# A change to a kernel

A Trainium2 kernel in raw Bass. Each change is traced through the code before it is run; then its result is given, and at the end why.

## The inputs

From the reference program:

~~~python
D_MODEL = 1024
BATCH = 1
SEQ = 256
DEPTH = 2
N_META = 16
N_HEADS = 16
N_KV_HEADS = 4
HEAD_DIM = 64
GROUP = N_HEADS // N_KV_HEADS
WINDOW = 128
BLOCK = 128
ATTN_SCALE = 1.0 / math.sqrt(HEAD_DIM)
Q_DIM = N_HEADS * HEAD_DIM
KV_DIM = N_KV_HEADS * HEAD_DIM
QKV_DIM = Q_DIM + 2 * KV_DIM
NEG_INF = -1e30
NUM_BUCKETS = 32
MAX_EXACT = NUM_BUCKETS // 2
MAX_DISTANCE = 128
RWKV_HEAD = 64
RWKV_HEADS = D_MODEL // RWKV_HEAD
D_DECAY_LORA = 64
D_AAA_LORA = 64
D_GATE_LORA = 160
GN_EPS = 64e-5
D_FF = int(round(8 * D_MODEL / 3 / 256)) * 256
N_EXPERTS = 8
TOP_K = 2
D_FF_EXPERT = 7 * D_MODEL // 2
ALPHA = (2 * DEPTH) ** 0.25
BETA = (8 * DEPTH) ** -0.25
LN_EPS = 1e-5
N_ATTN = (DEPTH + 1) // 2
N_RWKV = DEPTH // 2
kernel_name = "hybrid_swa_sink_rwkv7_moe_deepnorm"
~~~

The reference program's inputs, by name, type and shape:

~~~text
x: float32 [1, 256, 1024]
meta_tokens: float32 [16, 1024]
rel_bias: float32 [32, 16]
ln_mix_g: float32 [2, 1024]
ln_mix_b: float32 [2, 1024]
ln_ffn_g: float32 [2, 1024]
ln_ffn_b: float32 [2, 1024]
attn_w_qkv: float32 [1, 1024, 1536]
attn_b_qkv: float32 [1, 1536]
attn_sinks: float32 [1, 16]
attn_w_o: float32 [1, 1024, 1024]
rwkv_mu: float32 [1, 6, 1024]
rwkv_w0: float32 [1, 1024]
rwkv_w1: float32 [1, 1024, 64]
rwkv_w2: float32 [1, 64, 1024]
rwkv_a0: float32 [1, 1024]
rwkv_a1: float32 [1, 1024, 64]
rwkv_a2: float32 [1, 64, 1024]
rwkv_g1: float32 [1, 1024, 160]
rwkv_g2: float32 [1, 160, 1024]
rwkv_k_k: float32 [1, 1024]
rwkv_k_a: float32 [1, 1024]
rwkv_r_k: float32 [1, 16, 64]
rwkv_w_rkv: float32 [1, 3, 1024, 1024]
rwkv_lnx_g: float32 [1, 1024]
rwkv_lnx_b: float32 [1, 1024]
rwkv_w_o: float32 [1, 1024, 1024]
ffn_w_gu: float32 [1, 1024, 5632]
ffn_w_down: float32 [1, 2816, 1024]
moe_router: float32 [1, 1024, 8]
moe_w_gu: float32 [1, 8, 1024, 7168]
moe_w_down: float32 [1, 8, 3584, 1024]
~~~

## The kernel

This version passes the check below. Parts that the changes do not touch are left out, as marked.

~~~python
from contextlib import ExitStack
import numpy as np
import concourse.bass as bass
from concourse import mybir
from concourse.alu_op_type import AluOpType as ALU
F32, I32 = mybir.dt.float32, mybir.dt.int32
F32R = mybir.dt.float32r
ACT = mybir.ActivationFunctionType
AX = mybir.AxisListType
P = 128
D = 1024
KC = D // P
N_META, SEQ = 16, 256
T = N_META + SEQ
HEADS, KV_HEADS, HD = 16, 4, 64
WINDOW = 128
D_FF, D_FFE, EXPERTS = 2816, 3584, 8
FT, FTE = D_FF // P, D_FFE // P
ALPHA = 4 ** 0.25
LN_EPS, GN_EPS = 1e-5, 64e-5
DECAY = float(np.exp(-0.5))
NEG = -1e30
TILES = 16
SLOTS = 7
SL_K, SL_V, SL_Q, SL_WO = 0, 1, 2, 6
SL_GU = SL_WO + 4
SL_DN = SL_GU + FT
SL_RKV = SL_DN + FT * KC // TILES
SL_O2 = SL_RKV + 12
SL_MOE = SL_O2 + 4
SL_EXPERT = FTE + FTE * KC // TILES
N_SLABS = SL_MOE + EXPERTS * SL_EXPERT
Q_TILES = [(0, 96, 96), (96, 96, 192), (192, 80, 224)]
KEYS = [[(0, 0, N_META), (1, N_META, 96)], [(0, 0, N_META), (1, N_META, 192)], [(0, 0, N_META), (1, 64, T)]]
KN_AT = [0, 97, 290]
KN_ALL = 515
KN_MAX = 225
V_TILES = [[(0, 96)], [(0, 128), (1, 64)], [(2, 128), (3, 96)]]
V_ROWS = [(2, 0, 0, 0, 16), (2, 16, 0, 64, 64), (2, 80, 1, 0, 48), (3, 0, 1, 48, 80), (3, 80, 4, 0, 16)]
UNITS = [(r // 2, 2 * s + r % 2) for s in range(4) for r in range(6)]
KEPT_K, KEPT_V = 4, 7
Q_MAX = 96
LINE = 2 * T - 1
CH = 64
N_CH = 1 + SEQ // CH
START = [0] + [N_META + CH * i for i in range(SEQ // CH)]
TEXT = slice(N_META, T)
LEVELS = [2, 4, 8, 16, 32]
VECS = ["g0", "b0", "g1", "b1", "g2", "b2", "g3", "b3", "mu_r", "mu_k", "mu_v", "mu_w", "mu_a", "mu_g",
        "w0", "a0", "k_k", "k_a", "r_k", "lnx_g", "lnx_b", "b_q"]
VCOL = {n: KC * i for i, n in enumerate(VECS)}
VCOL["b_k"] = KC * len(VECS)
N_VEC = KC * len(VECS) + 2
ON_SCALAR = ("um", "bk", "xm", "sam", "y")
ON_GPSIMD = ("otm", "ttm0", "ttm")
def recurrence_order():
    def halves(names, c, i=0):
        return [(x, c, i, g) for x in names for g in range(2)]
    parts = {}
    for c in range(N_CH):
        more = ["bk"] if c < N_CH - 1 else []
        parts["first", c] = (halves(["b_ra", "k_ra", "l_v"] + more, c),
                             halves(["b_ra", "k_ra", "ttm0", "ttm", "tm0", "tm", "vnat"] + more, c))
        for i in range(len(levels_of(c))):
            both = ("tu", "tut") if i < len(levels_of(c)) - 1 else ("tut",)
            parts["level", c, i] = (halves(["u"], c, i) + [(x, c, i, g) for g in range(2) for x in both],
                                    halves(["otm", "um", "t+"], c, i))
        parts["x", c] = halves(["x"], c), halves(["xm"], c)
        parts["sa", c] = halves(["sa"], c), halves(["sam"], c)
        parts["y", c] = halves(["y"], c), halves(["y"], c)
        for i in range(2):
            parts[f"bonus{i}", c] = [("bonus", c, i, 0)], [("bonus", c, i, 0)]
        parts["s", c] = halves(["s"], c), halves(["st0", "st"], c)
    order = [("first", 0)] + [("level", 0, i) for i in range(len(levels_of(0)))]
    for c in range(N_CH):
        state = [("x", c), ("sa", c)] + ([("y", c)] if c else []) + ([("s", c)] if c < N_CH - 1 else [])
        if c == N_CH - 1:
            state[1:1], state[3:3] = [("bonus0", c)], [("bonus1", c)]
        ahead = []
        if c + 1 < N_CH:
            ahead = [("first", c + 1)] + [("level", c + 1, i) for i in range(len(levels_of(c + 1)))]
        while state or ahead:
            if state:
                order.append(state.pop(0))
            if ahead:
                order.append(ahead.pop(0))
    pe = [x for part in order for x in parts[part][0]]
    steps = [x for part in order for x in parts[part][1]]
    counts = [{x: n + 1 for n, x in enumerate(y)} for y in
              (pe, [x for x in steps if x[0] not in ON_SCALAR + ON_GPSIMD],
               [x for x in steps if x[0] in ON_SCALAR], [x for x in steps if x[0] in ON_GPSIMD])]
    return order, *counts
def tokens_of(c):
    return CH if c else N_META
def levels_of(c):
    return [b for b in LEVELS if b < tokens_of(c)]
PRE = {n: i + 1 for i, n in enumerate(["omk", "restart", "starts", "scan0", "scan1", "a_em", "sums", "k_em",
                                       "root", "k", "kk0", "kk1", "kk2", "a", "kk_e1", "wc", "st"])}
PRE_A = {n: i + 1 for i, n in enumerate(["e1", "em", "square0", "square", "kk", "em_omk", "sqrt"])}
ITEMS = [(x, m) for names, ms in (("wa", (0, 1)), ("g", (0, 1, 2, 3)), ("wa", (2, 3)), ("g", (4, 5, 6, 7)),
                              ("wa", (4, 5, 6, 7))) for m in ms for x in names]
R_BANK = [0, 1, 2, 3, 2, 3, 0, 1]
GROUP = 512
GROUPS = D_FFE // GROUP
SL_GROUP = 4
CAP = 96
TOKENS = T - N_META
TT = TOKENS // P
PASSES = -(-TOKENS // CAP)
HALF = EXPERTS // 2 * CAP
JOBS = 2 * KC
RT_SEL, RT_EXP, RT_POS, RT_FLAG, RT_GATES = 7, 9, 10, 12, 18
GN_NORMED, GN_SUM, GN_ROOT = 9, 17, 18
def gn_scaled(k):
    return GN_ROOT + (1 if k == 0 else 2 * k)
def gn_out(k):
    return GN_ROOT + (2 * k + 3 if k < KC - 1 else 2 * KC)
LN_READY = 10
FRONT = 6
ARENA = 28800
SPARE = 2432
SL_YN, SL_SCATTER, SL_ADDED = 1, (1, 3), (3, 5)
SL_SLOTS, SL_PUT = 0, 1
EARLY = 2
MASKS = ["low2", "low2T", "upper_eq", "upper"] + [f"off{b}" for b in LEVELS] + ["eye64"]
def build(nc, A, OUT):
    ctx = ExitStack()
    with ctx:
        def sb(name, shape, dtype=F32):
            return ctx.enter_context(nc.sbuf_tensor(name, shape, dtype))
        def sem(name):
            return ctx.enter_context(nc.semaphore(name))
        ring = sb("ring", [P, SLOTS, TILES * P])
        h = sb("h", [P, KC, T])
        with nc.sbuf_tensor("z", [P, KC, T], F32) as z, nc.sbuf_tensor("sq", [P, KC, T], F32) as sq:
            pass
        z_r, sq_r = sb("z_rounded", [P, KC, T], F32R), sb("sq_rounded", [P, KC, T], F32R)
        rstd = sb("rstd", [P, T])
        eye = sb("eye", [P, P])
        ones_d = sb("ones_d", [P, P])
        same_head = sb("same_head", [P, P])
        mean_head = sb("mean_head", [P, P])
        vec = sb("vec", [P, N_VEC])
        wc = sb("wc", [P, KC, N_CH])
        flag = ctx.enter_context(nc.sbuf_tensor("flag", [P, 1], I32))
        with nc.sbuf_tensor("arena", [P, ARENA], F32) as arena, nc.sbuf_tensor("spare", [P, SPARE], F32) as spare:
            pass
        def rounded(name, start, shape):
            with ExitStack() as place:
                if start:
                    place.enter_context(nc.sbuf_tensor(f"before_{name}", [P, start], F32R))
                return place.enter_context(nc.sbuf_tensor(name, shape, F32R))
        PS = ctx.enter_context(nc.psum_tensor("PS", [P, 8, 512], F32))
        scratch = nc.dram_tensor("bias_lines", (HEADS, 2 * LINE), F32, kind="Internal").ap()
        def carve(start, *shape, memory=arena):
            n = int(np.prod(shape))
            assert start + n <= memory.shape[1], (start, shape)
            v = memory[:, start:start + n]
            if len(shape) == 1:
                return v
            names = "abcde"[:len(shape)]
            return v.rearrange(f"p ({' '.join(names)}) -> p {' '.join(names)}", **dict(zip(names, shape)))
        masks = carve(0, len(MASKS), CH, memory=spare)
        to_head = carve(len(MASKS) * CH, KC, HEADS, memory=spare)
        from_head = carve(len(MASKS) * CH + KC * HEADS, KC, P, memory=spare)[0:HEADS]
        def quarter(x, i):
            return x[:, GROUP * i:GROUP * (i + 1)]
        def columns_of(l):
            return slice(N_META if l > 1 else 0, T)
        def v_of(name, m):
            return vec[:, VCOL[name] + m:VCOL[name] + m + 1]
        def v_all(name, n=T):
            return vec[:, VCOL[name]:VCOL[name] + KC].unsqueeze(2).broadcast_to([P, KC, n])
        qx = carve(0, KC, T)
        kx = carve(2176, 2, T + 1)
        kx_last = carve(2722, 2, KN_MAX)
        vn = carve(3172, 4, 256)
        v_tail = carve(17704, 256)
        bias = carve(4196, HEADS * KN_ALL)
        pr = carve(12436, 4, 2, KN_MAX)
        prT = carve(14236, 2, 2, 2, 2, 96)
        o_hi = rounded("o_hi", 15784, [P, KC, T])
        o_lo = rounded("o_lo", 15784 + KC * T, [P, KC, T])
        line = carve(17960, 2 * LINE)
        onehot = carve(19046, 2 * LINE)
        rbias = carve(20132, HEADS)
        bv = carve(20148, 256)
        sinks = carve(20404, HEADS)
        mn = carve(20560, 4, 2)
        den = carve(20568, 4, 2)
        rden = carve(20576, 2)
        ones_row = carve(20432, P)
        def bias_of(t):
            n = Q_TILES[t][2] + 1
            s = HEADS * KN_AT[t]
            return bias[:, s:s + HEADS * n].rearrange("p (h k) -> p h k", h=HEADS)
        dh_hi = rounded("dh_hi", 0, [P, FT, T])
        dh_lo = rounded("dh_lo", FT * T, [P, FT, T])
        h_hi = rounded("h_hi", 2 * FT * T, [P, KC, T])
        h_lo = rounded("h_lo", 2 * FT * T + KC * T, [P, KC, T])
        FREE = 2 * (FT + KC) * T
        sg = carve(FREE, T)
        gu = carve(FREE + T, T)
        dh = carve(FREE + 2 * T, 2, T)
        r_ = carve(0, KC, T)
        k_ = carve(2176, KC, T)
        v_ = carve(4352, KC, T)
        kk = carve(6528, KC, T)
        a_ = carve(8704, KC, T)
        cum = carve(10880, KC, T)
        g_ = carve(13056, KC, T)
        OV = 15232
        mix_w, mix_a, mix_g = carve(0, KC, T), carve(2176, KC, T), carve(4352, KC, T)
        lora1 = carve(12928, KC, 288)
        g2 = carve(17408, 2, D)
        w2a2 = carve(19584, D)
        hidden = carve(6528, 3, T)
        mix = [carve(OV, KC, T), carve(0, KC, T), carve(OV, KC, T)]
        mix_hi = [sq_r, rounded("mix_k_hi", 6528, [P, KC, T]), sq_r]
        mix_lo = [rounded("mix_lo", OV, [P, KC, T]), rounded("mix_k_lo", 0, [P, KC, T])]
        mix_lo.append(mix_lo[0])
        omk = carve(1856, KC, memory=spare)
        restart = carve(1856 + KC, 2, T, memory=spare)
        out_hi = rounded("out_hi", 2176, [P, KC, T])
        out_lo = rounded("out_lo", 4352, [P, KC, T])
        e1 = carve(OV + T * KC, KC, T)
        em = cum
        slot = [carve(OV + 512 * i, KC, CH) for i in range(7)]
        um, otm, xm, sam, st, *vnat = slot
        pair = [carve(OV + 512 * (7 + 2 * i), 2, KC, CH) for i in range(6)]
        b_ra, k_ra, bk_nat = pair[0:2], pair[2:4], pair[4:6]
        gated_y = carve(6528, KC, T)
        mrb, ltm = [x[:, 0] for x in b_ra], [x[:, 1] for x in b_ra]
        mrk, mak = [x[:, 0] for x in k_ra], [x[:, 1] for x in k_ra]
        bnat, knat = [x[:, 0] for x in bk_nat], [x[:, 1] for x in bk_nat]
        r_kk = arena[:, 0:2 * 6528].rearrange("p (k x) -> p k x", k=2)
        t_both = [carve(OV + 512 * (19 + 2 * i), 2, KC, CH) for i in range(2)]
        tm, ttm = [t[:, 0] for t in t_both], [t[:, 1] for t in t_both]
        otm = [otm, carve(OV + 512 * 23, KC, CH)]
        WORK_AT = 2 * (KC * EXPERTS + FTE) * CAP
        x_hi = sb("x_hi", [P, KC, EXPERTS * CAP], F32R)
        x_lo = sb("x_lo", [P, KC, EXPERTS * CAP], F32R)
        hn_hi = rounded("hn_hi", 0, [P, TT, D])
        hn_lo = rounded("hn_lo", TT * D, [P, TT, D])
        hid_hi = sb("hid_hi", [P, FTE, CAP], F32R)
        hid_lo = sb("hid_lo", [P, FTE, CAP], F32R)
        experts = sb("experts", [P, ARENA - WORK_AT - 4 * TILES * P])
        w_hi = sb("w_hi", [P, 2, TILES * P], F32R)
        w_lo = sb("w_lo", [P, 2, TILES * P], F32R)
        put = sb("put", [P, EXPERTS, TOKENS], F32R)
        gates_hl = sb("gates_split", [P, TT, 2, EXPERTS], F32R)
        ones = sb("ones", [P, P])
        taken = [0]
        def next_of(*shape):
            taken[0] += int(np.prod(shape))
            return carve(taken[0] - int(np.prod(shape)), *shape, memory=experts)
        sge = next_of(GROUP)
        gue = next_of(GROUP)
        hid_rows = next_of(2, GROUP)
        router = next_of(KC, EXPERTS)
        lg = next_of(TT, EXPERTS)
        cmp_a = next_of(TT, EXPERTS, EXPERTS)
        cmp_b = next_of(TT, EXPERTS, EXPERTS)
        before = next_of(EXPERTS, EXPERTS)
        sel = next_of(TT, EXPERTS)
        ex = next_of(TT, EXPERTS)
        top = next_of(TT)
        gates = next_of(TT, EXPERTS)
        place = next_of(TT, EXPERTS)
        slot_gate = next_of(EXPERTS)
        most = next_of(1)
        places = next_of(PASSES * CAP + P)
        numbers = places[:, 0:PASSES * CAP]
        tri = places[:, PASSES * CAP:PASSES * CAP + P]
        sq_flat = sq_r[:, :, :].rearrange("p k t -> p (k t)")
        pick = sq_flat[:, 0:TT * EXPERTS * CAP].rearrange("p (t e c) -> p t e c", t=TT, e=EXPERTS)
        yn_hi, yn_lo = sq_flat[:, 0:D], sq_flat[:, D:2 * D]
        loaded = [sem(f"slab_loaded{j}") for j in range(SLOTS)]
        hi_set, slab_taken = sem("slab_rounded"), sem("slab_split")
        hi_free, slab_used = sem("rounded_weights_used"), sem("slab_multiplied")
        part_hi, part_lo = sem("slab_quarters_rounded"), sem("slab_quarters_split")
        h_hi_set, h_split = sem("h_rounded"), sem("h_split")
        dense_sig, dense_gate, gu_free = sem("dense_sigmoid"), sem("dense_gate"), sem("dense_hidden")
        dense_hi, dense_split = sem("dense_hidden_rounded"), sem("dense_hidden_split")
        mix_hi_set, mix_split = sem("mix_rounded"), sem("mix_split")
        out_hi_set, out_split = sem("rwkv_out_rounded"), sem("rwkv_out_split")
        gated = sem("expert_sigmoids")
        rows_set, gate_used = sem("hidden_rows_set"), sem("gate_times_sigmoid")
        hidT_ps, hid_hi_set, hid_split = sem("hidden_T_in_psum"), sem("rounded_hidden_set"), sem("hidden_split")
        hn_ps, hn_hi_set, hn_split = sem("tokens_T_in_psum"), sem("tokens_T_rounded"), sem("tokens_T_split")
        x_hi_ps, x_lo_ps = sem("gathered_hi_in_psum"), sem("gathered_lo_in_psum")
        x_hi_kept, x_lo_kept = sem("gathered_hi_kept"), sem("gathered_lo_kept")
        s_early, s_const = sem("vectors_and_eye_loaded"), sem("consts_loaded")
        s_sink_cols, s_vrows = sem("sink_columns_set"), sem("value_rows_moved")
        s_attn = sem("attn_consts_loaded")
        s_h0, s_bv, s_sinks = sem("h0_loaded"), sem("value_bias_loaded"), sem("sinks_loaded")
        s_lora1, s_lora2 = sem("lora_in_loaded"), sem("lora_out_loaded")
        s_router = sem("router_loaded")
        s_line_ps = sem("bias_line_in_psum")
        s_line = sem("bias_line_kept")
        s_line_out = sem("bias_line_stored")
        s_bias = [sem(f"bias{t}_loaded") for t in range(len(Q_TILES))]
        s_ones = sem("ones_row_set")
        qkv_kept = sem("qkv_kept")
        sc_ps, sc_dve = sem("scores_in_psum"), sem("scores_dve_steps")
        sc_exp, sc_norm = sem("probs_exponentiated"), sem("probs_normalised")
# ... lines 307 to 411 left out
            def sum_front(l):
                cols = columns_of(l)
                pool.wait_ge(zsum[l], 2)
                pool.tensor_tensor(out=sq[:, KC - 1, cols], in0=z[:, 0, cols], in1=z[:, 1, cols], op=ALU.add)\
                    .then_inc(z_front[l], 1)
                for m in range(2, FRONT):
                    pool.wait_ge(zsum[l], m + 1)
                    pool.wait_ge(z_front[l], m - 1)
                    pool.tensor_tensor(out=sq[:, KC - 1, cols], in0=sq[:, KC - 1, cols], in1=z[:, m, cols], op=ALU.add)\
                        .then_inc(z_front[l], 1)
# ... lines 422 to 433 left out
                def mask(name):
                    i = MASKS.index(name)
                    return masks[:, i:i + 1, 0:n].broadcast_to([P, KC // 2, n])
# ... lines 437 to 471 left out
        def _(pe):
            def products(n, b, width, pieces, tokens_stay=False, before=None):
                def mm(out, w, x, start, stop):
                    return pe.matmul(out, x, w, start=start, stop=stop) if tokens_stay else \
                        pe.matmul(out, w, x, start=start, stop=stop)
# ... lines 477 to 493 left out
                    def before(i):
                        _, m, k = tiles[i]
                        if k == 0 and kept is not None and m + before_out >= 8:
                            pe.wait_ge(kept, m + before_out - 7)
                        if m == 0:
                            pe.wait_ge(ready[0], ready[1](k))
# ... lines 500 to 522 left out
            def before(t):
                if t < KC:
                    pe.wait_ge(h_split, t + 1)
# ... lines 526 to 553 left out
            def scores(u):
                t, m = UNITS[u]
                q0, qn, kn = Q_TILES[t]
                pe.wait_ge(qkv_kept, KEPT_V + 2 * (m // 2 + 1))
                if u:
                    pe.wait_ge(sc_dve, 2 * u - 1)
                for p in range(2):
                    o = slice(64 * p, 64 * p + 64)
                    mm = pe.matmul(PS[0:qn, p, 0:kn + 1], qx[o, m, T - q0 - qn:T - q0],
                                   (kx_last if t == 2 else kx)[o, m // 4, 0:kn + 1], start=True, stop=True)
                mm.then_inc(sc_ps, 1)
            def transposes(u):
                t, m = UNITS[u]
                qn, parts = Q_TILES[t][1], V_TILES[t]
                pe.wait_ge(sc_norm, u + 1)
                if u >= 2:
                    pe.wait_ge(pT_kept, u - 1)
                for p in range(2):
                    for i, (_, n) in enumerate(parts):
                        at = qn * (len(parts) * p + i)
                        mm = pe.transpose(PS[0:n, 2 + u % 2, at:at + qn], pr[0:qn, u % 4, p, 1 + P * i:1 + P * i + n],
                                          eye[0:qn, 0:qn])
                mm.then_inc(pT_ps, 1)
# ... lines 577 to 614 left out
                    def before(t):
                        if t == 0:
                            pe.wait_ge(gu_free, 2 * j + (f + 1))
                        if f == 0 and t % 2 == 0:
                            pe.wait_ge(h_split, KC + t // 2 + 1)
# ... lines 620 to 638 left out
            def bank_free(i):
                if i >= 8:
                    x = ITEMS[i - 8][0] == "g"
                    pe.wait_ge(g_kept if x else l2_kept,
                               len([0 for y in ITEMS[:i - 7] if (y[0] == "g") == x]))
# ... lines 644 to 661 left out
            def head_rows_of_k():
                pe.wait_ge(pre_act, PRE_A["square"])
                pe.wait_ge(rkv_kept, 16)
                for m in range(KC):
                    mm = pe.matmul(PS[0:HEADS, 7, 0:T], to_head[:, m, :], z[:, m, :], start=m == 0, stop=m == KC - 1)
                mm.then_inc(pre_pe, 1)
            def norms_of_k():
                pe.wait_ge(pre_dve, PRE["root"])
                pe.wait_ge(r_kept, 2)
                for m in range(6):
                    pe.matmul(PS[:, (4 + m) % 8, 0:T], from_head[:, m, :], rstd[0:HEADS, :], start=True, stop=True)
                for m in range(6, KC):
                    for i in range(2):
                        mm = pe.matmul(PS[:, 4 + 2 * (m - 6) + i, T:T + T // 2], from_head[:, m, :],
                                       rstd[0:HEADS, T // 2 * i:T // 2 * (i + 1)], start=True, stop=True)
                mm.then_inc(pre_pe, 1)
# ... lines 678 to 717 left out
            def per_head(g, b, n_out, width, *pairs, col=0):
                for m in range(4 * g, 4 * g + 4):
                    at = col + CH * (m - 4 * g)
                    for i, (lhsT, rhs) in enumerate(pairs):
                        for p in range(2):
                            mm = pe.matmul(PS[64 * p:64 * p + n_out, b + g, at:at + width],
                                           lhsT(m, p), rhs(m, p), start=i == 0, stop=i == len(pairs) - 1)
                mm.then_inc(c_pe, 1)
            def by_feature(x, c):
                return lambda m, p: x[64 * p:64 * p + 64, m, START[c]:START[c] + tokens_of(c)]
            def rows_of(x, c):
                return lambda m, p: x[64 * p:64 * p + 64, m, START[c]:START[c] + CH]
            def by_token(x, c, width):
                return lambda m, p: x[64 * p:64 * p + tokens_of(c), m, 0:width]
            def with_r_kk(x, c, g, b):
                n = tokens_of(c)
                for m in range(4 * g, 4 * g + 4):
                    out = PS[:, b + g, 2 * CH * (m % 4):2 * CH * (m % 4 + 1)].rearrange("p (k t) -> p k t", k=2)
                    for p in range(2):
                        mm = pe.matmul(out[64 * p:64 * p + CH, :, 0:n], rows_of(x, c)(m, p),
                                       r_kk[64 * p:64 * p + 64, :, T * m + START[c]:T * m + START[c] + n],
                                       start=True, stop=True)
                mm.then_inc(c_pe, 1)
            def transposed(g, b, col, x, n):
                for m in range(4 * g, 4 * g + 4):
                    for p in range(2):
                        mm = pe.matmul(PS[64 * p:64 * p + CH, b + g, col + CH * (m % 4):col + CH * (m % 4 + 1)],
                                       x(m, p), masks[64 * p:64 * p + 64, MASKS.index("eye64"), :],
                                       start=True, stop=True)
                return mm
            state = lambda m, p: st[64 * p:64 * p + 64, m, :]
            order, _, DV, AV, PV = recurrence_order()
            def dv(g, name, c, i=0):
                for s, count in ((c_dve, DV), (c_act, AV), (c_pool, PV)):
                    if (name, c, i, g) in count:
                        pe.wait_ge(s, count[name, c, i, g])
# ... lines 754 to 756 left out
            for part, c, *level in order:
                n, q = tokens_of(c), c % 2
                last = len(levels_of(c)) - 1
                if part == "first":
                    A, B, K, V = (rows_of(x, c) for x in (kk, a_, k_, v_))
# ... lines 762 to 841 left out
            def tokens_at(t):
                return slice(N_META + P * t, N_META + P * (t + 1))
# ... lines 844 to 848 left out
            def tokens_to_rows():
                for t in range(TT):
                    for k in range(KC):
                        mm = pe.transpose(PS[:, 2 * t + k // 4, P * (k % 4):P * (k % 4) + P],
                                          h[:, k, tokens_at(t)], eye[:, :])
                    mm.then_inc(hn_ps, 1)
# ... lines 855 to 877 left out
            def gates_of_slots(o):
                pe.wait_ge(rt_dve, RT_GATES)
                for e in range(EXPERTS):
                    for t in range(TT):
                        mm = pe.matmul(PS[0:CAP, 4, 2 * EXPERTS * e:2 * EXPERTS * (e + 1)], pick[:, t, e, :],
                                       gates_hl[:, t, :, :].rearrange("p i e -> p (i e)"), start=t == 0, stop=t == TT - 1)
                mm.then_inc(slots_ps, 1)
            def slots_to_tokens(o):
                pe.wait_ge(slots_kept, o + 1)
                for e in range(EXPERTS):
                    for t in range(TT):
                        mm = pe.transpose(PS[0:CAP, 4 + e // 2, TOKENS * (e % 2) + P * t:TOKENS * (e % 2) + P * (t + 1)],
                                          pick[:, t, e, :].bitcast(F32), eye[:, :])
                mm.then_inc(put_ps, 1)
            def scatter(q, e, part):
                pe.wait_ge(yn_split, 2 * q + (part + 1))
                bank = 4
                if part and e == EXPERTS - 1:
                    bank = 6
                elif part:
                    pe.wait_ge(zsum[3], 4 * q + 3)
                for m in range(4 * part, 4 * part + 4):
                    out = PS[:, bank + m % 4 // 2, TOKENS * (m % 2):TOKENS * (m % 2 + 1)]
                    pe.matmul(out, yn_hi[0:CAP, P * m:P * m + P], put[0:CAP, e, :], start=True, stop=False)
                    mm = pe.matmul(out, yn_lo[0:CAP, P * m:P * m + P], put[0:CAP, e, :], start=False, stop=True)
                mm.then_inc(scattered, 1)
# ... lines 904 to 917 left out
            def sums_of_last_norm(added):
                for k in range(KC):
                    pe.wait_ge(zsum[3], added + k // 2 + 1)
                    mm = pe.matmul(PS[:, 0, TEXT], ones_d[:, :], z[:, k, TEXT], start=k == 0, stop=k == KC - 1)
                return mm
            def expert(o, q, e):
                def hidden_transposed(g):
                    pe.wait_ge(rows_set, GROUPS * q + (g + 1))
                    if g >= 2:
                        pe.wait_ge(hid_split, GROUPS * q + (g - 1))
                    elif g == 0 and e:
                        pe.wait_ge(zsum[3], 4 * q + 1)
                    elif g == 0:
                        pe.wait_ge(put_kept, 2 * o + 2)
                    for j in range(GROUP // P):
                        mm = pe.transpose(PS[:, 4 + g % 2, CAP * j:CAP * (j + 1)],
                                          hid_rows[0:CAP, g % 2, P * j:P * (j + 1)], eye[0:CAP, 0:CAP])
                    mm.then_inc(hidT_ps, 1)
# ... lines 936 to 989 left out
            def round_slab(n):
                act.wait_ge(loaded[n % SLOTS], 16 * (n // SLOTS + 1))
                if n >= 2:
                    act.wait_ge(hi_free, n - 1)
                    act.wait_ge(slab_taken, n - 1)
                act.activation(w_hi[:, n % 2, :], ring[:, n % SLOTS, :], ACT.Copy).then_inc(hi_set, 1)
            def round_quarter(n, i):
                if i == 0:
                    act.wait_ge(loaded[n % SLOTS], 16 * (n // SLOTS + 1))
                    act.wait_ge(hi_free, n - 1)
                    act.wait_ge(slab_taken, n - 1)
                act.activation(quarter(w_hi[:, n % 2, :], i), quarter(ring[:, n % SLOTS, :], i), ACT.Copy)\
                   .then_inc(hi_set if i == 3 else part_hi, 1)
# ... lines 1003 to 1038 left out
            def keep_queries(s):
                act.wait_ge(slab_used, SL_Q + s + 1)
                for m in (2 * s, 2 * s + 1):
                    act.activation(qx[:, m, ::-1], PS[:, 6 + m % 2, 0:T], ACT.Identity, bias=v_of("b_q", m))\
                       .then_inc(qkv_kept, 1)
            def exps(u):
                q0, qn, kn = Q_TILES[UNITS[u][0]]
                act.wait_ge(sc_dve, 2 * (u + 1))
                for p in range(2):
                    a = act.activation(pr[0:qn, u % 4, p, 0:kn + 1], pr[0:qn, u % 4, p, 0:kn + 1], ACT.Exp, scale=-1.0,
                                       bias=mn[0:qn, u % 4, p:p + 1], accum_out=den[0:qn, u % 4, p:p + 1])
                a.then_inc(sc_exp, 1)
            def keep_out(w):
                t, m = UNITS[2 * w]
                q0, qn, kn = Q_TILES[t]
                act.wait_ge(o_ps, w + 1)
                act.activation(o_hi[:, m:m + 2, q0:q0 + qn],
                               PS[:, 4 + w % 2, 0:2 * qn].rearrange("p (m q) -> p m q", m=2), ACT.Copy).then_inc(o_kept, 1)
            def keep_transposed(u):
                t, m = UNITS[u]
                qn, parts = Q_TILES[t][1], V_TILES[t]
                act.wait_ge(pT_ps, u + 1)
                src = PS[:, 2 + u % 2, 0:2 * len(parts) * qn].rearrange("p (b i q) -> p b i q", b=2, i=len(parts))
                for i, (_, n) in enumerate(parts):
                    a = act.activation(prT[0:n, u // 2 % 2, :, i, m % 2, 0:qn], src[0:n, :, i, ::-1], ACT.Copy)
                a.then_inc(pT_kept, 1)
# ... lines 1065 to 1085 left out
            def round_hidden(f):
                act.wait_ge(gu_free, f + 3)
                act.activation(dh_hi[:, f, :], dh[:, f % 2, :], ACT.Copy).then_inc(dense_hi, 1)
# ... lines 1089 to 1100 left out
            def round_mix(i, ks):
                for k in ks:
                    act.wait_ge(mixed, 24 + 8 * i + k + 1)
                    act.activation(mix_hi[i][:, k, :], mix[i][:, k, :], ACT.Copy).then_inc(mix_hi_set, 1)
# ... lines 1105 to 1196 left out
            def round_rows(o):
                for t in range(TT):
                    act.wait_ge(hn_ps, TT * o + (t + 1))
                    act.activation(hn_hi[:, t, :].rearrange("p (b c) -> p b c", b=2), PS[:, 2 * t:2 * t + 2, :],
                                   ACT.Copy).then_inc(hn_hi_set, 1)
            def keep_gathered(o):
                for j in range(JOBS):
                    half, k = divmod(j, KC)
                    act.wait_ge(x_hi_ps, JOBS * o + (j + 1))
                    act.activation(x_hi[:, k, HALF * half:HALF * (half + 1)], PS[:, 2 * (j % 4), 0:HALF],
                                   ACT.Copy).then_inc(x_hi_kept, 1)
            def round_expert_slab(q, i):
                n = SL_MOE + i
                act.wait_ge(loaded[n % SLOTS], 96 * q + 16 * (n // SLOTS + 1))
                act.wait_ge(hi_free, SL_EXPERT * q + (n - 1))
                act.wait_ge(slab_taken, SL_EXPERT * q + (n - 1))
                act.activation(w_hi[:, n % 2, :], ring[:, n % SLOTS, :], ACT.Copy).then_inc(hi_set, 1)
# ... lines 1214 to 1235 left out
            def round_out(q, e, o=None):
                for i in range(2):
                    if i == 0 and o is not None:
                        act.wait_ge(out_half, o + 1)
                    else:
                        act.wait_ge(slab_used, SL_EXPERT * q + (SL_MOE + SL_EXPERT))
                    act.activation(yn_hi[0:CAP, GROUP * i:GROUP * (i + 1)], PS[0:CAP, 6 + i, :], ACT.Copy,
                                   scale=slot_gate[0:CAP, e:e + 1]).then_inc(yn_rounded, 1)
# ... lines 1244 to 1268 left out
                def __init__(self, s, n=0):
                    self.s, self.n = s, n
                def step(self, ins):
                    self.n = self.n + 1
                    ins.then_inc(self.s, 1)
                    dve.wait_ge(self.s, self.n)
                def mark(self, ins):
                    self.n = self.n + 1
                    ins.then_inc(self.s, 1)
            tt = lambda o, a, b, op=ALU.mult: dve.tensor_tensor(out=o, in0=a, in1=b, op=op)
            def split_slab(n):
                dve.wait_ge(hi_set, n + 1)
                if n >= 2:
                    dve.wait_ge(slab_used, n - 1)
                tt(w_lo[:, n % 2, :], ring[:, n % SLOTS, :], w_hi[:, n % 2, :].bitcast(F32), ALU.subtract)\
                    .then_inc(slab_taken, 1)
            def left(lo, x, hi, wait, value, done):
                dve.wait_ge(wait, value)
                tt(lo, x, hi.bitcast(F32), ALU.subtract).then_inc(done, 1)
            def residual(l, base, chunks, cols=slice(0, T)):
                slabs = KC * chunks // TILES
                for n in range(slabs):
                    dve.wait_ge(slab_used, base + n + 1)
                    for m in range(KC):
                        if (chunks * (m + 1) - 1) // TILES == n:
                            dve.scalar_tensor_tensor(out=z[:, m, cols], in0=h[:, m, cols], scalar=ALPHA, in1=PS[:, m, cols],
                                                     op0=ALU.mult, op1=ALU.add).then_inc(zsum[l], 1)
                    if base + n + 2 < SL_MOE and n < slabs - 1:
                        split_slab(base + n + 2)
# ... lines 1298 to 1316 left out
            def split_normed(k):
                dve.wait_ge(h_hi_set, KC + k + 1)
                dve.wait_ge(ln_dve[0], 11 + k)
                dve.scalar_tensor_tensor(out=h_lo[:, k, :], in0=z[:, k, :], scalar=v_of("b0", k),
                                         in1=h_hi[:, k, :].bitcast(F32), op0=ALU.add, op1=ALU.subtract).then_inc(h_split, 1)
# ... lines 1322 to 1330 left out
            def biased(u):
                t, m = UNITS[u]
                q0, qn, kn = Q_TILES[t]
                if m == 0:
                    dve.wait_ge(s_bias[t], 32)
                dve.wait_ge(sc_ps, u + 1)
                if u >= 4:
                    dve.wait_ge(pT_ps, u - 3)
                sc.step(dve.scalar_tensor_tensor(
                    out=pr[0:qn, u % 4, :, 0:kn + 1],
                    in0=PS[0:qn, 0:2, 0:kn + 1], scalar=-HD ** -0.5, in1=bias_of(t)[0:qn, 2 * m:2 * m + 2, :], op0=ALU.mult, op1=ALU.subtract))
                sc.mark(dve.tensor_reduce(out=mn[0:qn, u % 4, :], in_=pr[0:qn, u % 4, :, 0:kn + 1], axis=AX.X, op=ALU.min))
            def split_out(w):
                t, m = UNITS[2 * w]
                q0, qn, kn = Q_TILES[t]
                left(o_lo[:, m:m + 2, q0:q0 + qn], PS[:, 4 + w % 2, 0:2 * qn].rearrange("p (m q) -> p m q", m=2),
                     o_hi[:, m:m + 2, q0:q0 + qn], o_kept, w + 1, o_split)
# ... lines 1348 to 1374 left out
            def split_hidden(f):
                left(dh_lo[:, f, :], dh[:, f % 2, :], dh_hi[:, f, :], dense_hi, f + 1, dense_split)
# ... lines 1377 to 1391 left out
            def shift(k):
                dve.wait_ge(ln_act[1], LN_READY + k)
                tt(z[:, k, 1:T], h[:, k, 0:T - 1], h[:, k, 1:T], ALU.subtract)
                s.mark(dve.tensor_scalar(z[:, k, 0:1], h[:, k, 0:1], -1.0, None, ALU.mult))
            def mixture(out, name, k):
                dve.scalar_tensor_tensor(out=out[:, k, :], in0=z[:, k, :], scalar=v_of(name, k),
                                         in1=h[:, k, :], op0=ALU.mult, op1=ALU.add).then_inc(mixed, 1)
            def split_mix(i, k):
                dve.wait_ge(mixed, 24 + 8 * i + k + 1)
                left(mix_lo[i][:, k, :], mix[i][:, k, :], mix_hi[i][:, k, :], mix_hi_set, 8 * i + k + 1, mix_split)
            def keep_gate(m):
                i = ITEMS.index(("g", m))
                dve.wait_ge(l2_ps, i + 1)
                dve.tensor_copy(g_[:, m, :], PS[:, i % 8, 0:T]).then_inc(g_kept, 1)
# ... lines 1406 to 1427 left out
            def pre(name, ins):
                s.step(ins)
                assert s.n == PRE[name], name
            def keep_r(m):
                dve.wait_ge(pre_act, PRE_A["e1"])
                dve.memset(r_[:, m, 0:N_META], 0.0)
                tt(r_[:, m, TEXT], PS[:, R_BANK[m], TEXT], e1[:, m, TEXT]).then_inc(r_kept, 1)
# ... lines 1435 to 1503 left out
            def gated_bonus(i):
                dve.wait_ge(c_dve, DV["bonus", N_CH - 1, i, 0])
                for m in range(4 * i, 4 * i + 4):
                    gn.mark(dve.scalar_tensor_tensor(out=z[:, m, TEXT], in0=z[:, m, TEXT], scalar=v_of("lnx_b", m),
                                                     in1=g_[:, m, TEXT], op0=ALU.add, op1=ALU.mult))
            def step(ins):
                ins.then_inc(c_dve, 1)
                steps.append(ins)
            def begin():
                if len(steps) > 1:
                    dve.wait_ge(c_dve, len(steps) - 1)
            def mask(name, n):
                i = MASKS.index(name)
                return masks[:, i:i + 1, 0:n].broadcast_to([P, KC // 2, n])
# ... lines 1518 to 1520 left out
                def both(product, out, a, b=None, op=ALU.mult, width=n):
                    for g in range(2):
                        one(g, product, out, a, b, op, width)
                def one(g, product, out, a, b=None, op=ALU.mult, width=n):
                    def half(x):
                        if isinstance(x, int):
                            return PS[:, x + g, 0:256].rearrange("p (m t) -> p m t", m=4)[:, :, 0:width]
                        return x if x.shape[1] == KC // 2 else x[:, 4 * g:4 * g + 4, 0:width]
                    if product:
                        dve.wait_ge(c_pe, PT[product, c, i, g])
                    begin()
                    step(dve.tensor_copy(half(out), half(a)) if b is None else tt(half(out), half(a), half(b), op))
# ... lines 1533 to 1577 left out
            def scale(k):
                dve.wait_ge(gn_pool, k + 1)
                dve.wait_ge(gn_pe, KC + 2 + k)
                gn.mark(dve.scalar_tensor_tensor(out=r_[:, k, TEXT], in0=gated_y[:, k, TEXT], scalar=v_of("lnx_g", k),
                                                 in1=PS[:, k, TEXT], op0=ALU.mult, op1=ALU.mult))
                assert gn.n == gn_scaled(k)
            def split_output(k):
                dve.wait_ge(gn_dve, gn_out(k))
                left(out_lo[:, k, TEXT], r_[:, k, TEXT], out_hi[:, k, TEXT], out_hi_set, k + 1, out_split)
# ... lines 1587 to 1599 left out
            def split_expert_slab(q, i):
                n = SL_MOE + i
                dve.wait_ge(hi_set, SL_EXPERT * q + (n + 1))
                dve.wait_ge(slab_used, SL_EXPERT * q + (n - 1))
                tt(w_lo[:, n % 2, :], ring[:, n % SLOTS, :], w_hi[:, n % 2, :].bitcast(F32), ALU.subtract)\
                    .then_inc(slab_taken, 1)
# ... lines 1606 to 1625 left out
            def split_rows(o):
                for t in range(TT):
                    dve.wait_ge(hn_hi_set, TT * o + (t + 1))
                    two_banks = lambda x: x.rearrange("p (b c) -> p b c", b=2)
                    tt(two_banks(hn_lo[:, t, :]), PS[:, 2 * t:2 * t + 2, :], two_banks(hn_hi[:, t, :]).bitcast(F32),
                       ALU.subtract).then_inc(hn_split, 1)
            def build_picks(first):
                four = [P, TT, EXPERTS // 2, CAP]
                for half in range(2):
                    at = slice(4 * half, 4 * half + 4)
                    tt(pick[:, :, at, :], first.unsqueeze(1).unsqueeze(1).broadcast_to(four),
                       place[:, :, at].unsqueeze(3).broadcast_to(four), ALU.is_equal).then_inc(picked, 1)
            def keep_gathered(o):
                for j in range(JOBS):
                    half, k = divmod(j, KC)
                    dve.wait_ge(x_lo_ps, JOBS * o + (j + 1))
                    dve.tensor_copy(x_lo[:, k, HALF * half:HALF * (half + 1)], PS[:, 2 * (j % 4) + 1, 0:HALF])\
                        .then_inc(x_lo_kept, 1)
# ... lines 1644 to 1660 left out
            def keep_slot_gates(o):
                dve.wait_ge(slots_ps, o + 1)
                at = 2 * EXPERTS + 1
                dve.tensor_copy(slot_gate[0:CAP, :], PS[0:CAP, 4, 0:at * EXPERTS - EXPERTS:at]).then_inc(pads, 1)
                dve.wait_ge(pads, o + 1)
                tt(slot_gate[0:CAP, :], slot_gate[0:CAP, :], PS[0:CAP, 4, EXPERTS:at * EXPERTS:at], ALU.add)\
                    .then_inc(slots_kept, 1)
            def split_out(q, e):
                for i in range(2):
                    at = slice(GROUP * i, GROUP * (i + 1))
                    dve.wait_ge(yn_rounded, 2 * q + (i + 1))
                    dve.scalar_tensor_tensor(out=yn_lo[0:CAP, at], in0=PS[0:CAP, 6 + i, :], scalar=slot_gate[0:CAP, e:e + 1],
                                             in1=yn_hi[0:CAP, at].bitcast(F32), op0=ALU.mult, op1=ALU.subtract)\
                       .then_inc(yn_split, 1)
            def add_out(q, part, bank=4):
                dve.wait_ge(scattered, 2 * q + (part + 1))
                for i in range(2):
                    m = 4 * part + 2 * i
                    at = z[:, m:m + 2, N_META:T]
                    tt(at, at, PS[:, bank + i, :].rearrange("p (m t) -> p m t", m=2), ALU.add).then_inc(zsum[3], 1)
# ... lines 1681 to 1726 left out
def slabs_of(tiles):
    n = tiles.shape[0] // TILES
    return tiles.reshape(n, TILES, P, P).transpose(0, 2, 1, 3).reshape(n, P, TILES * P)
def tiles_of(w):
    k, m = w.shape
    return w.reshape(k // P, P, m // P, P).transpose(2, 0, 1, 3).reshape(-1, P, P)
def gate_up_tiles(w):
    k, f = w.shape
    t = w.reshape(k // P, P, 2, f // 2 // P, P).transpose(3, 2, 0, 1, 4)
    return t.reshape(-1, P, P)
def chunked(v):
    return v.reshape(-1, P).T
def t5_buckets():
    n = np.arange(T)
    f = np.maximum(n, 1).astype(np.float32)
    large = 16 + (np.log(f / np.float32(16)) / np.float32(np.log(8.0)) * np.float32(16)).astype(np.int32)
    return np.where(n < 16, n, np.minimum(large, 31))
# ... lines 1744 to 1761 left out
    before = np.broadcast_to((np.arange(8)[None, :] < np.arange(8)[:, None]).astype(np.float32), (P, 8, 8))
# ... lines 1763 to 1773 left out
def head_order():
    return [4 * (2 * (m // 4) + p) + m % 4 for m in range(8) for p in range(2)]
# ... lines 1776 to 1810 left out
def kernel(**inputs):
    import concourse.bacc as bacc
    from concourse.bass_utils import run_bass_kernel_spmd
    nc = bacc.Bacc("TRN2", target_bir_lowering=False, num_devices=1)
    arrays = {f"in_{n}": np.ascontiguousarray(a) for n, a in
              layout(**{n: np.asarray(a) for n, a in inputs.items()}).items()}
    A = {n[3:]: nc.dram_tensor(n, a.shape, F32, kind="ExternalInput").ap() for n, a in arrays.items()}
    out = nc.dram_tensor("out", (P, KC, SEQ), F32, kind="ExternalOutput").ap()
    build(nc, A, out)
    got = run_bass_kernel_spmd(nc, [arrays], core_ids=[0]).results[0]["out"]
    return np.ascontiguousarray(got.transpose(2, 1, 0).reshape(1, SEQ, D))
~~~

## The check

Each version is built for the chip and then run in the instruction-level simulator with its race detector on. The run must end, and the outputs must be finite and agree with the reference within bounds. A version can fail by a data race, a semaphore race, a deadlock, NaN or inf, wrong values, a read of memory that it has not written, or a refusal by the build. The simulator fills memory that was never written with NaN and refuses most reads of bytes that still belong to an earlier tile.

## Change 1, to the kernel above

~~~diff
--- before.py
+++ after.py
@@ -103,7 +103,7 @@
 GROUP = 512
 GROUPS = D_FFE // GROUP
 SL_GROUP = 4
-CAP = 96
+CAP = 80
 TOKENS = T - N_META
 TT = TOKENS // P
 PASSES = -(-TOKENS // CAP)
~~~

### Trace

1. The diff has one hunk: `CAP = 96` becomes 80. It alters `PASSES`, `HALF`, `WORK_AT`, the shapes of `x_hi`, `x_lo`, `hid_hi`, `hid_lo`, `experts`, `places` and `pick`, the expert matmul and transpose widths, and the addresses of `hn_hi`, `hn_lo` and everything carved from `experts`.

2. Derived numbers. `TOKENS` is 256, so `PASSES = -(-TOKENS // CAP)` goes from 3 to 4, covering 4*80 = 320 places. `HALF = EXPERTS // 2 * CAP` goes from 384 to 320. `GROUPS` stays 7 and `SL_EXPERT` stays 28+14 = 42, so slab numbers do not move.

3. Does SBUF still fit? `WORK_AT = 2*(64+28)*80` = 14720 words against 17664. `experts` has 28800-14720-8192 = 5888 against 2944. The x and hid tensors plus `experts` total 20608 both times, so `w_hi` still begins at word 20608 and no byte is added.

4. Do the carves fit `experts`? 512+512+1024+64+16+128+128+64+16+16+2+16+16+8+1 = 2523, and `places` is 320+128 = 448. The sum is 2971 of 5888 (before: 2939 of 2944). The assertion in `carve` holds.

5. Does `hn_hi` now reach live data? `rounded("hn_hi", 0, ...)` follows `x_lo`, so it starts at 2*8*640 = 10240, and the hn pair ends at 14336. `hid_hi` and `hid_lo` span 10240 to 14720, so the pair lies inside them, as 12288..16384 lay inside 12288..17664. It touches neither `x_lo` nor `experts`.

6. `pick` takes 2*8*80 = 1280 words of `sq_flat`, which has 2176. It shared bytes with `yn_hi` at 1536 words too; the smaller span adds no overlap.

7. PSUM. Gathering writes `PS[:, 2 * (j % 4), 0:HALF]`, 320 columns in one bank. `hidden_transposed` writes at 0, 80, 160 and 240, ending at 320. `slots_to_tokens` writes 256 columns at 0 or 256 on 80 partitions. `gates_of_slots` uses 16e..16e+16, ending at 128. All stay within a bank.

8. Is 80 partitions a problem, being no multiple of 32? The Trainium skill's PSUM page says bits of partitions 80..95 are set with their data untouched. The readers use `PS[0:CAP, ...]`, and the visible groups begin with `start=True`, so stale bits are cleared. `scatter` contracts over `yn_hi[0:CAP]` and `put[0:CAP]`, both 80 rows. `eye[0:CAP, 0:CAP]` matches the transposed rows.

9. What of a second pass, taken when an expert gets 81 to 96 tokens? Printed waits carry the indices. For q=0, q=8 and q=31, `96 * q + 16 * (n // SLOTS + 1)` adds 0, 768 and 2976; 42 slabs over 7 slots give exactly six loads, or 96, per q. `hi_set` adds 42*q. `hn_ps` adds 2 per pass, `x_hi_ps` 16, `put_kept` 2. At e=0 `2 * o + 2` gives 2, then 4, and 8 on the last pass. `scatter` waits for `4 * q + 3`, matching four increments per q in `add_out`. None names 96 or 3.

10. Who supplies places 288..319? `numbers = places[:, 0:PASSES * CAP]`, while `layout` and the load are left out; whether the array follows `PASSES` is not printed. The same holds for the flag behind `RT_FLAG`.

11. The moved addresses: `router` goes from 19712 to 16768, `before` from 20048 to 17104, `places` from 20187 to 17243. The old spots lay over the recurrence pairs (`ltm[0]` at 19328..19840, `pair[1]` from 19840); the new ones over `sam` (16768..17280) and `st` (17280..17792). Could the loads land while those are read? The last chunk reads `sam` and `st` through its "y" step. The load needed a wait for chunk 4's `ltm[0]` already; whether it reaches past "y" is in omitted lines. A finding cannot rest on that.

12. `sge` at 14720 covers the tail of `g_` (to 15232) and `gue` covers `um`. Both are expert-phase buffers. `g_` is last read in the printed code by `gated_bonus`, before the output slabs that `h` and routing depend on, so that dependence chain orders them.

13. Weighing: space, banks, shapes and pass counts close. The riskiest new access is the load of `router` and `places` over `sam` and `st`, whose wait is unseen; the closed neighbour is `hn_hi`, whose pair lies inside the span of `hid_hi` and `hid_lo`. No printed line yields a fault, so the forecast is a pass, with a data race as the main alternative.

Verdict before the run: it passes the check (chance of passing: 70 in 100).

### Result

The version passed the check.

## Why change 1 passed

A near version failed with a data race:

~~~text
RaceCondition: Single-core race (core 0)
WRITE(experts) without proper synchronization with prior op WRITE(hn_lo) which is DVE instruction #668, but this WRITE is only synchronized with DVE instructions through #666.
Prior Instruction I-24375 : DVE TensorTensor wait:S[tokens_T_rounded]>=2 out=[dt.float32r@hn_lo_set+1024:[[2048, 128], [1, 1024]]] in=[dt.float32@PS_set+1024:[[4096, 128], [1, 1024]], dt.float32@hn_hi_set+1024:[[2048, 128], [1, 1024]]] op=AluOpType.subtract  update:S[tokens_T_split]++1
[cut]
~~~

From that version to this one:

~~~diff
--- before.py
+++ after.py
@@ -104,5 +104,5 @@
 GROUPS = D_FFE // GROUP
 SL_GROUP = 4
-CAP = 72
+CAP = 80
 TOKENS = T - N_META
 TT = TOKENS // P
~~~

The tightest place is the tail of `hn_lo`. `hn_hi` and `hn_lo` are placed by `rounded` after `x_lo`, at word 128*CAP of the old arena, and need 2 * TT * D = 4096 words. `hid_hi` and `hid_lo` start at the same word with 2 * FTE * CAP = 56*CAP words, and `experts` follows them. The pair therefore stays clear of `experts` where 56*CAP >= 4096, as it is for any CAP from 74 up.

At 80 the pair spans 10240..14336 and `experts` begins at 14720, so 384 words are spare. At 96 the spare is 1280. At 72 the pair spans 9216..13312 while `experts` begins at 13248, so the last 64 words of `hn_lo` lie under the first carve, `sge`.

The message fits: WRITE(experts) is not ordered after WRITE(hn_lo), DVE instruction #668, because the writer had waited only through #666. The prior instruction writes `hn_lo_set+1024`, the second row, whose tail overlaps. The later write is likely to `sge`; its line is not shown. `PASSES` is 4 at both 72 and 80, so the pass count does not separate them. The deciding rule comes from the code's addresses, and the message confirms it. The simulator's pass settles nothing about the chip.

The trace in hindsight. The forecast was right. Step 5 decided it: `hn_hi` and `hn_lo` end at 14336, below `experts` at 14720. It did not give the 384-word margin, and step 13 called the load of `router` and `places` the riskiest access, where the near run shows the `hn_lo` tail.

Step 9 is false in its words "None names 96 or 3": the quoted waits contain `96 * q` and `4 * q + 3`. That 96 is 16 times six loads per slot, not CAP. The other recomputed numbers hold.

Steps 10 and 11 rested on left-out lines. The pass settles, for this simulated run, that the length of `numbers` and the ordering of the moved loads caused no failure.

To carry over. When a capacity constant shrinks buffers that a fixed-size temporary overlays, compute the temporary's end against the next live buffer, here 4096 words against 56*CAP, since no wait ordered the near run's write to that neighbour after `hn_lo`.
